# Rehoming the second half of the output-projection high weights, with matching changes to the conversion slots and the first gate-weight loads

A Trainium2 kernel in raw Bass, reviewed for correctness before it was run.

## The reference

~~~python
import math
import jax, jax.numpy as jnp
from jax import lax
import numpy as np
D_MODEL = 1024
BATCH = 1
SEQ = 512
DEPTH = 1
DEC_BATCH = 1
DEC_SEQ = 256
PAST_LEN = 128
MLA_HEADS = 8
MLA_NOPE_DIM = 64
MLA_ROPE_DIM = 32
MLA_V_DIM = 64
Q_LORA_RANK = 256
KV_LORA_RANK = 128
ROPE_THETA = 10000.0
DIFF_HEADS = 4
DIFF_HEAD_DIM = 64
MLA_WIDTH = MLA_HEADS * MLA_V_DIM
DIFF_WIDTH = DIFF_HEADS * 2 * DIFF_HEAD_DIM
MIX_WIDTH = MLA_WIDTH + DIFF_WIDTH
IN_SIZES = (Q_LORA_RANK, KV_LORA_RANK, MLA_ROPE_DIM, DIFF_WIDTH, DIFF_WIDTH, DIFF_WIDTH)
IN_WIDTH = Q_LORA_RANK + KV_LORA_RANK + MLA_ROPE_DIM + 3 * DIFF_WIDTH
N_EXPERTS = 16
N_GROUPS = 4
EXPERTS_PER_GROUP = N_EXPERTS // N_GROUPS
TOP_K = 2
D_FF_EXPERT = 512
Q_BLOCK = 128
LN_EPS = 1e-5
RMS_EPS = 1e-6
ALPHA = (2 * DEPTH) ** 0.25
BETA = (8 * DEPTH) ** -0.25
kernel_name = "hybrid_mla_diffattn_grouped_moe_encoder"
def layer_norm(x, g, b):
    xf = x.astype(jnp.float32)
    mu = jnp.mean(xf, axis=-1, keepdims=True)
    var = jnp.mean(jnp.square(xf - mu), axis=-1, keepdims=True)
    return ((xf - mu) * lax.rsqrt(var + LN_EPS) * g + b).astype(x.dtype)
def rms_norm(x, g, eps):
    xf = x.astype(jnp.float32)
    return (xf * lax.rsqrt(jnp.mean(jnp.square(xf), axis=-1, keepdims=True) + eps) * g).astype(x.dtype)
def rope_tables(seq):
    inv = 1.0 / (ROPE_THETA ** (jnp.arange(0, MLA_ROPE_DIM, 2, dtype=jnp.float32) / MLA_ROPE_DIM))
    ang = jnp.arange(seq, dtype=jnp.float32)[:, None] * inv[None, :]
    return jnp.cos(ang), jnp.sin(ang)
def apply_rope(x, cos, sin):
    x1, x2 = jnp.split(x.astype(jnp.float32), 2, axis=-1)
    return jnp.concatenate([x1 * cos - x2 * sin, x2 * cos + x1 * sin], axis=-1).astype(x.dtype)
def to_blocks(x):
    b, s = x.shape[0], x.shape[1]
    x = x.reshape((b, s // Q_BLOCK, Q_BLOCK) + x.shape[2:])
    return jnp.moveaxis(x, 1, 0)
def from_blocks(o):
    o = jnp.moveaxis(o, 0, 1)
    return o.reshape((o.shape[0], -1) + o.shape[3:])
def mla_attention(q_nope, q_rope, k_nope, k_rope, v):
    scale = (MLA_NOPE_DIM + MLA_ROPE_DIM) ** -0.5
    def block(args):
        qn, qr = args
        s = (jnp.einsum('bqhd,bkhd->bhqk', qn, k_nope).astype(jnp.float32)
             + jnp.einsum('bqhr,bkr->bhqk', qr, k_rope).astype(jnp.float32))
        p = jax.nn.softmax(s * scale, axis=-1).astype(v.dtype)
        return jnp.einsum('bhqk,bkhd->bqhd', p, v)
    return from_blocks(lax.map(block, (to_blocks(q_nope), to_blocks(q_rope))))
def diff_attention(q1, q2, k1, k2, v, lam):
    s_len = k1.shape[1]
    scale = DIFF_HEAD_DIM ** -0.5
    slopes = 2.0 ** (-8.0 * jnp.arange(1, DIFF_HEADS + 1, dtype=jnp.float32) / DIFF_HEADS)
    kpos = jnp.arange(s_len, dtype=jnp.float32)
    starts = jnp.arange(s_len // Q_BLOCK, dtype=jnp.float32) * Q_BLOCK
    def block(args):
        q1b, q2b, start = args
        qpos = start + jnp.arange(Q_BLOCK, dtype=jnp.float32)
        bias = -slopes[:, None, None] * jnp.abs(qpos[:, None] - kpos[None, :])[None]
        p1 = jax.nn.softmax(jnp.einsum('bqhd,bkhd->bhqk', q1b, k1).astype(jnp.float32) * scale + bias, axis=-1)
        p2 = jax.nn.softmax(jnp.einsum('bqhd,bkhd->bhqk', q2b, k2).astype(jnp.float32) * scale + bias, axis=-1)
        p = (p1 - lam * p2).astype(v.dtype)
        return jnp.einsum('bhqk,bkhd->bqhd', p, v)
    return from_blocks(lax.map(block, (to_blocks(q1), to_blocks(q2), starts)))
def token_mixer(x, layer_idx, w_in, g_q, g_kv, w_uq, w_ukv, lam_q1, lam_k1, lam_q2, lam_k2, g_sub, w_o):
    b, s, _ = x.shape
    h = x @ w_in
    offs = np.cumsum(IN_SIZES)[:-1].tolist()
    c_q, c_kv, k_rope, dq, dk, dv = jnp.split(h, offs, axis=-1)
    q = (rms_norm(c_q, g_q, RMS_EPS) @ w_uq).reshape(b, s, MLA_HEADS, MLA_NOPE_DIM + MLA_ROPE_DIM)
    q_nope, q_rope = q[..., :MLA_NOPE_DIM], q[..., MLA_NOPE_DIM:]
    kv = (rms_norm(c_kv, g_kv, RMS_EPS) @ w_ukv).reshape(b, s, MLA_HEADS, MLA_NOPE_DIM + MLA_V_DIM)
    k_nope, v_mla = kv[..., :MLA_NOPE_DIM], kv[..., MLA_NOPE_DIM:]
    cos, sin = rope_tables(s)
    q_rope = apply_rope(q_rope, cos[None, :, None, :], sin[None, :, None, :])
    k_rope = apply_rope(k_rope, cos[None], sin[None])
    o_mla = mla_attention(q_nope, q_rope, k_nope, k_rope, v_mla).reshape(b, s, MLA_WIDTH)
    dq = dq.reshape(b, s, DIFF_HEADS, 2, DIFF_HEAD_DIM)
    dk = dk.reshape(b, s, DIFF_HEADS, 2, DIFF_HEAD_DIM)
    dv = dv.reshape(b, s, DIFF_HEADS, 2 * DIFF_HEAD_DIM)
    lam_init = 0.8 - 0.6 * math.exp(-0.3 * layer_idx)
    lam = (jnp.exp(jnp.sum(lam_q1.astype(jnp.float32) * lam_k1.astype(jnp.float32)))
           - jnp.exp(jnp.sum(lam_q2.astype(jnp.float32) * lam_k2.astype(jnp.float32))) + lam_init)
    o_d = diff_attention(dq[..., 0, :], dq[..., 1, :], dk[..., 0, :], dk[..., 1, :], dv, lam)
    o_d = (rms_norm(o_d, g_sub, LN_EPS) * (1.0 - lam_init)).reshape(b, s, DIFF_WIDTH)
    return jnp.concatenate([o_mla, o_d], axis=-1) @ w_o
def grouped_moe(x, w_router, b_router, w_gate, w_up, w_down):
    b, s, d = x.shape
    xt = x.reshape(-1, d)
    scores = jax.nn.sigmoid((xt @ w_router).astype(jnp.float32))
    biased = scores + b_router.astype(jnp.float32)
    grp = biased.reshape(-1, N_GROUPS, EXPERTS_PER_GROUP)
    grp_score = jnp.sum(lax.top_k(grp, TOP_K)[0], axis=-1)
    g_idx = jnp.argmax(grp_score, axis=-1)
    in_group = (jnp.arange(N_EXPERTS) // EXPERTS_PER_GROUP)[None, :] == g_idx[:, None]
    _, e_idx = lax.top_k(jnp.where(in_group, biased, -jnp.inf), TOP_K)
    w_sel = jnp.take_along_axis(scores, e_idx, axis=-1)
    w_sel = w_sel / jnp.sum(w_sel, axis=-1, keepdims=True)
    gates = jnp.sum(jax.nn.one_hot(e_idx, N_EXPERTS, dtype=jnp.float32) * w_sel[..., None], axis=1)
    gates = gates.astype(x.dtype)
    y = jnp.zeros_like(xt)
    for e in range(N_EXPERTS):
        h = jax.nn.silu(xt @ w_gate[e]) * (xt @ w_up[e])
        y = y + gates[:, e:e + 1] * (h @ w_down[e])
    return y.reshape(b, s, d)
def trunk(x, ln0_g, ln0_b, w_in, g_q, g_kv, w_uq, w_ukv, lam_q1, lam_k1, lam_q2, lam_k2,
          g_sub, w_o, ln1_g, ln1_b, w_router, b_router, w_gate, w_up, w_down, ln2_g, ln2_b):
    x = layer_norm(x, ln0_g, ln0_b)
    for l in range(DEPTH):
        mix = token_mixer(x, l, w_in[l], g_q[l], g_kv[l], w_uq[l], w_ukv[l], lam_q1[l], lam_k1[l],
                          lam_q2[l], lam_k2[l], g_sub[l], w_o[l])
        x = layer_norm(ALPHA * x + mix, ln1_g[l], ln1_b[l])
        ffn = grouped_moe(x, w_router, b_router, w_gate[l], w_up[l], w_down[l])
        x = layer_norm(ALPHA * x + ffn, ln2_g[l], ln2_b[l])
    return x
def setup_inputs(seed: int = 0) -> dict:
    key = jax.random.key(seed)
    ks = jax.random.split(key, 26)
    def nrm(k, shape, scale):
        return jax.random.normal(k, shape, jnp.float32) * scale
    return {
        'x_prompt': nrm(ks[0], (BATCH, SEQ, D_MODEL), 1.0),
        'x_sample': nrm(ks[1], (DEC_BATCH, DEC_SEQ, D_MODEL), 1.0),
        'ln0_g': 1.0 + nrm(ks[2], (D_MODEL,), 0.01),
        'ln0_b': nrm(ks[3], (D_MODEL,), 0.01),
        'w_in': nrm(ks[4], (DEPTH, D_MODEL, IN_WIDTH), D_MODEL ** -0.5),
        'g_q': 1.0 + nrm(ks[5], (DEPTH, Q_LORA_RANK), 0.01),
        'g_kv': 1.0 + nrm(ks[6], (DEPTH, KV_LORA_RANK), 0.01),
        'w_uq': nrm(ks[7], (DEPTH, Q_LORA_RANK, MLA_HEADS * (MLA_NOPE_DIM + MLA_ROPE_DIM)), Q_LORA_RANK ** -0.5),
        'w_ukv': nrm(ks[8], (DEPTH, KV_LORA_RANK, MLA_HEADS * (MLA_NOPE_DIM + MLA_V_DIM)), KV_LORA_RANK ** -0.5),
        'lam_q1': nrm(ks[9], (DEPTH, DIFF_HEAD_DIM), 0.1),
        'lam_k1': nrm(ks[10], (DEPTH, DIFF_HEAD_DIM), 0.1),
        'lam_q2': nrm(ks[11], (DEPTH, DIFF_HEAD_DIM), 0.1),
        'lam_k2': nrm(ks[12], (DEPTH, DIFF_HEAD_DIM), 0.1),
        'g_sub': 1.0 + nrm(ks[13], (DEPTH, 2 * DIFF_HEAD_DIM), 0.01),
        'w_o': nrm(ks[14], (DEPTH, MIX_WIDTH, D_MODEL), BETA * MIX_WIDTH ** -0.5),
        'ln1_g': 1.0 + nrm(ks[15], (DEPTH, D_MODEL), 0.01),
        'ln1_b': nrm(ks[16], (DEPTH, D_MODEL), 0.01),
        'w_router': nrm(ks[17], (D_MODEL, N_EXPERTS), D_MODEL ** -0.5),
        'b_router': nrm(ks[18], (N_EXPERTS,), 0.01),
        'w_gate': nrm(ks[19], (DEPTH, N_EXPERTS, D_MODEL, D_FF_EXPERT), D_MODEL ** -0.5),
        'w_up': nrm(ks[20], (DEPTH, N_EXPERTS, D_MODEL, D_FF_EXPERT), D_MODEL ** -0.5),
        'w_down': nrm(ks[21], (DEPTH, N_EXPERTS, D_FF_EXPERT, D_MODEL), BETA * D_FF_EXPERT ** -0.5),
        'ln2_g': 1.0 + nrm(ks[22], (DEPTH, D_MODEL), 0.01),
        'ln2_b': nrm(ks[23], (DEPTH, D_MODEL), 0.01),
    }
def reference(x_prompt, x_sample, ln0_g, ln0_b, w_in, g_q, g_kv, w_uq, w_ukv, lam_q1, lam_k1,
              lam_q2, lam_k2, g_sub, w_o, ln1_g, ln1_b, w_router, b_router, w_gate, w_up, w_down,
              ln2_g, ln2_b):
    y_prompt = trunk(x_prompt, ln0_g, ln0_b, w_in, g_q, g_kv, w_uq, w_ukv, lam_q1, lam_k1, lam_q2, lam_k2,
                     g_sub, w_o, ln1_g, ln1_b, w_router, b_router, w_gate, w_up, w_down, ln2_g, ln2_b)
    y_sample = trunk(x_sample, ln0_g, ln0_b, w_in, g_q, g_kv, w_uq, w_ukv, lam_q1, lam_k1, lam_q2, lam_k2,
                     g_sub, w_o, ln1_g, ln1_b, w_router, b_router, w_gate, w_up, w_down, ln2_g, ln2_b)
    return (y_prompt, y_sample)
_drawn_inputs = setup_inputs
def setup_inputs(seed=0):
    import zlib
    import numpy as np
    out = dict(_drawn_inputs(seed))
    spreads = {}
    factors = {'g_q': 8.0,
     'g_kv': 8.0,
     'lam_q1': 3.614,
     'lam_k1': 8.0,
     'g_sub': 19.67,
     'ln1_b': 2.783,
     'ln2_g': 31.836,
     'ln2_b': 32.84,
     'lam_q2': 3.068,
     'lam_k2': 4.484}
    for name, (base, spread) in spreads.items():
        noise = np.random.default_rng([zlib.crc32(name.encode()), seed]).standard_normal(out[name].shape)
        drawn = base * np.exp(spread * noise) if base else spread * noise
        out[name] = __import__('jax').numpy.asarray(drawn.astype(out[name].dtype))
    for name, factor in factors.items():
        out[name] = (out[name] * factor).astype(out[name].dtype)
    return out
~~~

## The kernel before

This version read memory that it had not written, or went out of bounds:

~~~text
RuntimeError: Attempt to read data for sbuf tensor wo_h10_159 (id: 116) accessed memory that's potentially conflicting with
  - gbeat_258 (line 317, 
~~~

Parts that the change does not touch are left out, as marked.

~~~python
import math
import concourse.bass as bass
from concourse import mybir
F = mybir.dt.float32
FR = mybir.dt.float32r
I32 = mybir.dt.int32
ALU = mybir.AluOpType
ACT = mybir.ActivationFunctionType
AX = mybir.AxisListType.X
P = 128
D = 1024
KD = D // P
SEQ_P, SEQ_S = 512, 256
NT_P, NT_S = SEQ_P // P, SEQ_S // P
NT = NT_P + NT_S
TOK = NT * P
HEADS = 8
NOPE, ROPE, VDIM = 64, 32, 64
HALF = ROPE // 2
QK = NOPE + ROPE
QR, KVR = 256, 128
CW = QR + KVR + ROPE
DH = 4
DHD = 64
DW = DH * 2 * DHD
IN_W = CW + 3 * DW
NE, NG, EPG = 16, 4, 4
FF = 512
LN_EPS, RMS_EPS = 1e-5, 1e-6
ALPHA = 2.0 ** 0.25
LAM_INIT = 0.2
MLA_SCALE = QK ** -0.5
DIFF_SCALE = DHD ** -0.5
ALIBI_W = 2 * SEQ_P - P
SEQS = ((0, SEQ_P, NT_P), (SEQ_P, SEQ_S, NT_S))
MAX_MORE = (2 * TOK - 1) // P
MAX_TILES = NE + MAX_MORE + 1
KB = 1024
def encoder_trunk(nc, x_prompt, x_sample, ln0_g, ln0_b, w_in, g_q, g_kv, w_uq, w_ukv, lam_q1, lam_k1,
# ... lines 40 to 57 left out
    def sem(name):
        return nc.alloc_semaphore(name)
# ... lines 60 to 71 left out
    psum = [nc.alloc_psum_tensor(f"bank{i}", [P, 512], F) for i in range(8)]
# ... lines 73 to 86 left out
    wc_l = at("wc_l", 150, [P, KD, CW], FR)
    wc_h = at("wc_h", 163, [P, KD, CW], FR)
    ln_g = at("ln_g", 176, [P, D])
    ln_b = at("ln_b", 180, [P, D])
    craw = at("craw", 184, [P, NT, CW])
    dv_st = [[at(f"dv_st{i}{j}", 194 + 4 * i + 2 * j, [P, DW], FR) for j in range(2)] for i in range(2)]
    krd = at("krd", 202, [P, NT, 4, ROPE])
    kr = at("kr", 205, [P, NT, ROPE])
    ropetmp = at("ropetmp", 205.75, [P, 4, NT_P, HALF])
    junk = at("junk", 206.75, [P, QR], mybir.dt.bfloat16)
    mk_raw = at("mk_raw", 158, [P, HEADS * NOPE])
    mk_wl = at("mk_wl", 158, [P, HEADS * NOPE], FR)
    mk_wh = at("mk_wh", 160, [P, HEADS * NOPE], FR)
    mv_raw = at("mv_raw", 162, [P, HEADS * VDIM])
    mv_wl = at("mv_wl", 162, [P, HEADS * VDIM], FR)
    mv_wh = at("mv_wh", 164, [P, HEADS * VDIM], FR)
    mq_raw = [at(f"mq_raw{i}", 150 + 4 * i, [P, 2, 2, P]) for i in range(2)]
    mq_wl = [at(f"mq_wl{i}", 150 + 4 * i, [P, 2, 2, P], FR) for i in range(2)]
    mq_wh = [at(f"mq_wh{i}", 152 + 4 * i, [P, 2, 2, P], FR) for i in range(2)]
    k_h = [at(f"k_h{i}", (166, 6)[i], [P, TOK], FR) for i in range(2)]
    k_l = [at(f"k_l{i}", (169, 9)[i], [P, TOK], FR) for i in range(2)]
    q_h = [at(f"q_h{i}", (172, 12)[i], [P, TOK], FR) for i in range(2)]
    q_l = [at(f"q_l{i}", (175, 15)[i], [P, TOK], FR) for i in range(2)]
    q_raw = at("q_raw", 124, [P, SEQ_P])
    st_h = at("st_h", 118, [P, TOK], FR)
    st_l = at("st_l", 121, [P, TOK], FR)
    v_h = [at(f"v_h{i}", (132, 18)[i], [P, NT, 4 * VDIM], FR) for i in range(2)]
    v_l = [at(f"v_l{i}", (144, 24)[i], [P, NT, 4 * VDIM], FR) for i in range(2)]
    pT_h = [at(f"pT_h{x}", 178 + 16 * x, [P, SEQS[x][2], SEQS[x][1]], FR) for x in range(2)]
    pT_l = [at(f"pT_l{x}", 186 + 10 * x, [P, SEQS[x][2], SEQS[x][1]], FR) for x in range(2)]
    NME = 4
    me = [at(f"me{i}", 198 + 2 * i, [P, 512]) for i in range(NME)]
    mixM_h = at("mixM_h", 126, [P, HEADS // 2, TOK], FR)
    mixM_l = at("mixM_l", 138, [P, HEADS // 2, TOK], FR)
    mixD_h = at("mixD_h", 162, [P, DH, TOK], FR)
    mixD_l = at("mixD_l", 174, [P, DH, TOK], FR)
    dqk = [[at(f"{n}{i}", 78 + 18 * i + 3 * j, [P, TOK], FR) for j, n in enumerate(("dq_h", "dq_l", "dk_h", "dk_l"))]
           for i in range(2)]
    dvv = [[at(f"{n}{i}", 90 + 18 * i + 3 * j, [P, NT, P], FR) for j, n in enumerate(("dv_h", "dv_l"))] for i in range(2)]
    NEE = 3
    ee = [[at(f"ee{i}{m}", 114 + 4 * i + 2 * m, [P, 512]) for m in range(2)] for i in range(NEE)]
    bias_t = at("bias_t", 150, [P, ALIBI_W])
    pp = [at(f"pp{i}", 158 + 2 * i, [P, 512]) for i in range(2)]
    dpT_h = [at(f"dpT_h{i}", 198 + 4 * i, [P, 512], FR) for i in range(2)]
    dpT_l = [at(f"dpT_l{i}", 200 + 4 * i, [P, 512], FR) for i in range(2)]
    o_sb = [at(f"o_sb{i}", 206 + 0.5 * i, [P, P]) for i in range(2)]
    o_junk = at("o_junk", 207, [P, P])
    wo_h = [[at(f"wo_h{n}{c}", ((30, 34, 38, 42), (154, 186, 190, 194))[n][c], [P, D], FR) for c in range(4)] for n in range(2)]
    wo_raw = [[at(f"wo_raw{n}{c}", 46 + 16 * n + 4 * c, [P, D]) for c in range(4)] for n in range(2)]
    wo_l = [[at(f"wo_l{n}{c}", 46 + 16 * n + 4 * c, [P, D], FR) for c in range(4)] for n in range(2)]
    SCORE_BANKS = (0, 1, 7)
    NSB = len(SCORE_BANKS)
    mmax = small("mmax", [P, NSB])
    msum = small("msum", [P, NSB])
    mrec = small("mrec", [P, NSB])
    stats = small("stats", [P, 2, 2, 6])
    mv = small("mv", [P, NT, 2])
    rstd = small("rstd", [P, NT])
    ssq = small("ssq", [P, 2, NT])
    rms = small("rms", [P, 2, NT])
    lam_e = small("lam_e", [P, 2])
    lam_s = small("lam_s", [P, 2])
    negmax = small("negmax", [P, NEE, 2])
    esum = small("esum", [P, NEE, 2])
    erec = small("erec", [P, NEE, 2])
    osq = small("osq", [P, 2])
    orstd = small("orstd", [P, 2])
    xln_rows = nc.dram_tensor("xln_rows", (TOK, D), F).ap()
    dqk_rows = [nc.dram_tensor(f"dqk_{n}", (2 * DH, P, TOK), F).ap() for n in ("high", "low")]
    dv_rows = [nc.dram_tensor(f"dv_{n}", (TOK, DW), F).ap() for n in ("high", "low")]
    s_x = [sem(f"x_landed{t}") for t in range(NT)]
    s_lng, s_lnb = sem("ln_scale_landed"), sem("ln_offset_landed")
    s_wc = [sem(f"c_weights_landed{i}") for i in range(2)]
    s_wv = [sem(f"v_weights_landed{i}") for i in range(2)]
    s_const = sem("const_landed")
    CONSTS = 16 * 11
    s_ident = sem("ident_steps")
    s_var, s_rstd, s_xln, s_xst = sem("variance_ready"), sem("rstd_ready"), sem("xln_ready"), sem("xln_stored")
    s_tp, s_th, s_tl = sem("x_transposed"), sem("x_transposed_high"), sem("x_transposed_low")
    s_whigh, s_wlow_p, s_wlow_v = sem("weights_high"), sem("weights_low_gpsimd"), sem("weights_low_vector")
    s_c, s_cq = sem("c_projected"), sem("c_squared")
    s_ssq, s_rms, s_cn = sem("c_variance"), sem("c_rstd"), sem("c_normed")
    s_kr, s_krd = sem("k_rope_ready"), sem("k_rope_copies")
    s_lam = sem("lambda_parts")
    s_vst = [sem(f"dv_stored{i}") for i in range(2)]
    s_bst = sem("dqk_stored")
    s_wb = [sem(f"block_weights_landed{i}") for i in range(2)]
    s_mkv = [sem(f"mla_{n}_weights_landed") for n in "kv"]
    s_mq = [sem(f"mla_q_weights_landed{i}") for i in range(2)]
    s_f = {b: sem(f"filled_bank{b}") for b in (4, 5)}
    s_fh = {b: sem(f"filled_high{b}") for b in (4, 5)}
    s_fr = {b: sem(f"filled_released{b}") for b in (4, 5)}
    s_qh, s_ql = sem("mla_q_high"), sem("mla_q_low")
    m_sc, m_max, m_exp, m_rec, m_p = sem("mla_scores"), sem("mla_max"), sem("mla_exp"), sem("mla_reciprocal"), sem("mla_probs")
    m_pt, m_pth, m_ptl = sem("mla_probs_T"), sem("mla_probs_T_high"), sem("mla_probs_T_low")
# ... lines 182 to 186 left out
    s_pt, s_pth, s_ptl = sem("diff_probs_T"), sem("diff_probs_T_high"), sem("diff_probs_T_low")
    s_pv, s_sq, s_or = sem("diff_out"), sem("diff_out_squares"), sem("diff_out_rstd")
    s_osb, s_ot, s_oth, s_otl = sem("diff_out_normed"), sem("diff_out_T"), sem("mixD_high"), sem("mixD_low")
    s_wo = [sem(f"wo_landed{n}") for n in range(2)]
    s_o, s_y = sem("o_products"), sem("o_added")
    dve_steps = [0]
    def step(ins):
# ... lines 194 to 217 left out
    HW = D // 2
    NX = 2 * NT
# ... lines 220 to 229 left out
    BLOCK_OF = {0: 2, 1: 3, 2: 4, 4: 5, 5: 6, 6: 7}
    NEXT_BLOCK = {h - 1: b for h, b in BLOCK_OF.items() if h}
    V_SLOTS = {3 * NT + 2: 0, 3 * NT + 4: 1, 4 * NT: 2}
# ... lines 233 to 244 left out
            bank_order[5].append(("B", BLOCK_OF[h], 1))
    bank_of = {g: b for b in (4, 5) for g in bank_order[b]}
    nth = {g: i for b in (4, 5) for i, g in enumerate(bank_order[b])}
    nth_high = {g: i for b in (4, 5) for i, g in enumerate([g for g in bank_order[b] if g[0] != "Q"])}
    nth_q = {("Q", h, x): 2 * h + x for h in range(HEADS) for x in range(2)}
    def wait_filled(eng, g):
        eng.wait_ge(s_f[bank_of[g]], nth[g] + 1)
    def wait_high(eng, g):
        eng.wait_ge(s_fh[bank_of[g]], nth_high[g] + 1)
    def wait_released(eng, g):
        eng.wait_ge(s_fr[bank_of[g]], nth[g] + 1)
    def filled(g):
        bank = psum[bank_of[g]]
        if g[0] == "v":
            return bank[:], dv_st[g[1] % 2][0][:], dv_st[g[1] % 2][1][:]
        if g[0] == "V":
            vs = slice(2 * g[2], 2 * g[2] + 2)
            return bank[:].rearrange("p (t n) -> p t n", t=2), v_h[g[1]][:, vs, :], v_l[g[1]][:, vs, :]
        t0, n, _ = SEQS[g[2]]
        if g[0] == "B":
            return bank[:, 0:n], st_h[:, t0:t0 + n], st_l[:, t0:t0 + n]
        i = g[1] % 2
        r = slice(NOPE * i, NOPE * i + NOPE)
        return bank[r, 0:n], k_h[i][r, t0:t0 + n], k_l[i][r, t0:t0 + n]
    MT = HEADS * NT
    DT = DH * NT
    Z0 = MT + 1
    def mtile(g):
        h, i = g // NT, g % NT
        x = int(i >= NT_P)
        return h, x, SEQS[x][1], SEQS[x][2], i - NT_P * x
    def dtile(g):
        h, i = g // NT, g % NT
        x = int(i >= NT_P)
        return h, x, SEQS[x][1], SEQS[x][2], i - NT_P * x
    def unit_last(w):
        return (w // 2) * NT + (NT_P if w % 2 == 0 else NT) - 1
    def mla_free(h, x):
        return NT * (h - 2) + (NT_P if x == 0 else NT)
    B_PIECES = {2: (0, 0, 0, 7), 3: (0, 0, 7, 15), 5: (0, 0, 15, 17), 0: (-1, 0, 17, 24)}
    B_LATE = {0: (-1, 1, 0, 8), 1: (-1, 1, 8, 24)}
    KQ_SLOTS = {2: ("K", 0), 3: ("K", 1), 4: ("Q", 0), 5: ("Q", 1)}
    O_EARLY, O_LATE, O_ADDS_FIRST, O_ADDS_LAST = {}, {}, {}, {}
    for k in range(0, 4, 2):
        z = 3 + 3 * (k // 2)
        O_EARLY[z], O_LATE[z], O_ADDS_FIRST[z + 1] = ((k, 0, 6),), ((k, 6, 12),), k
        O_LATE[z + 1], O_EARLY[z + 2], O_ADDS_LAST[z + 2] = ((k + 1, 0, 6),), ((k + 1, 6, 12),), k + 1
    for k in range(4, 12):
        z = 9 + 2 * (k - 4)
        O_EARLY[z], O_LATE[z], O_EARLY[z + 1], O_ADDS_LAST[z + 1] = ((k, 0, 4),), ((k, 4, 8),), ((k, 8, 12),), k
    W_BANKS = (7, 4)
    ln1g_sb = at("ln1g_sb", 30, [P, D])
    ln1b_sb = at("ln1b_sb", 34, [P, D])
    ax = [at(f"ax{i}", (38, 198)[i], [P, D]) for i in range(2)]
    x1T = at("x1T", 202, [P, KD, P])
    raw = {X: [at(f"raw{X}{i}", 78 + 16 * n + 4 * i, [P, 2 * FF]) for i in range(4)] for n, X in enumerate("GUD")}
    raw_g2 = [at(f"rawG2{i}", (70, 194, 198, 202)[i], [P, 2 * FF]) for i in range(4)]
    def raw_of(X, t, i):
        return raw_g2[i] if X == "G" and isinstance(t, int) and t == 2 else raw[X][i]
    wh_ = {X: [at(f"e{X}h{i}", kb + 4 * i, [P, 2 * FF], FR) for i in range(4)] for X, kb in (("U", 6), ("D", 38), ("G", 126))}
    wl_ = {X: [at(f"e{X}l{i}", kb + 4 * i, [P, 2 * FF], FR) for i in range(4)] for X, kb in (("U", 22), ("D", 54))}
    wl_["G"] = [at(f"eGl{i}", (142, 146, 182, 186)[i], [P, 2 * FF], FR) for i in range(4)]
    x1_rows = nc.dram_tensor("x1_rows", (TOK + P, D), F).ap()
    acc_rows = nc.dram_tensor("acc_rows", (TOK + P, D), F).ap()
    cursor = [150 * KB]
    def tmp(name, shape, dt=F):
        n = 4
        for v in shape[1:]:
            n *= v
        off = cursor[0]
        cursor[0] += (n + 31) // 32 * 32
        assert cursor[0] <= 162 * KB, name
        return nc.alloc_sbuf_tensor_at(name, list(shape), dt, offset=base + off)
    BF = mybir.dt.bfloat16
    wr_sb = tmp("wr_sb", [P, KD, NE])
    br_sb = tmp("br_sb", [P, NE])
    before = tmp("before", [P, P], BF)
    ones = tmp("ones", [P, P], BF)
    i128 = tmp("i128", [P, P], BF)
    i32a = tmp("i32a", [P, P], I32)
    itile = tmp("itile", [P, MAX_TILES])
    iexp = tmp("iexp", [P, NE])
    iexp_up = tmp("iexp_up", [P, NE])
    unit = tmp("unit", [P, NE])
    prow = tmp("prow", [P, 1])
    padrow = tmp("padrow", [P, 1])
    tile_base = tmp("tile_base", [P, 2, NT])
    sg = tmp("sg", [P, NT, NE])
    bs = tmp("bs", [P, NT, NE])
    beat = tmp("beat", [P, NT * NG, EPG, EPG])
    rank = tmp("rank", [P, NT, NE])
    top2 = tmp("top2", [P, NT, NE])
    gscore = tmp("gscore", [P, NT, NG])
    gbeat = tmp("gbeat", [P, NT, NG, NG])
    grank = tmp("grank", [P, NT * NG])
# ... lines 340 to 380 left out
    s_lo = {X: sem(f"e{X}_low") for X in "GUD"}
    s_raw = {X: [sem(f"raw{X}{i}_landed") for i in range(4)] for X in "GUD"}
    def unit_src(X, e, i):
        if X == "D":
            return w_down[0, bass.ds(e, 1), i * P:(i + 1) * P, :].rearrange("a p n -> p (a n)")
        w = w_gate if X == "G" else w_up
        return w[0, bass.ds(e, 1), 2 * i * P:(2 * i + 2) * P, :].rearrange("a (c p) n -> p (a c) n", p=P)
    def unit_dst(X, i, t=0):
        dst = raw_of(X, t, i)[:]
        return dst if X == "D" else dst.rearrange("p (c n) -> p c n", c=2)
# ... lines 391 to 404 left out
    def front_sync(sp):
# ... lines 406 to 507 left out
        for t in range(NT):
            sp.dma_start(res[:, t, :], xln_rows[t * P:(t + 1) * P, :]).then_inc(s_x[t], 16)
        sp.wait_ge(s_pv, NT)
        load_diff(2)
        sp.wait_ge(s_pv, 2 * NT)
        load_diff(3)
    def front_pe(pe):
# ... lines 515 to 709 left out
        def diff_output(g):
# ... lines 711 to 717 left out
            pairs = three([(dpT_h[g % 2][:, j * P:(j + 1) * P], dpT_l[g % 2][:, j * P:(j + 1) * P],
                            vh[:, SEQS[x][0] // P + j, :], vl[:, SEQS[x][0] // P + j, :]) for j in range(nk)])
            products(out_bank(g), pairs).then_inc(s_pv, 1)
        def diff_turn_output(g):
            pe.wait_ge(s_osb, g + 1)
            nc.tensor.transpose(out_bank(g), o_sb[g % 2][:], ident[:]).then_inc(s_ot, 1)
        def o_part(k, first, end):
# ... lines 725 to 736 left out
            for c in range(4):
                hi, lo = mix_parts(n, c)
                pairs += three([(hi[:, ts], lo[:, ts], wo_h[n][c][:, ns], wo_l[n][c][:, ns])])
            for c in range(4):
                a, b = max(first, 3 * c), min(end, 3 * c + 3)
# ... lines 742 to 745 left out
            if end == 12:
                last.then_inc(s_o, 1)
        def diff_slot(z):
            if 0 <= z < DT:
# ... lines 750 to 824 left out
    def front_act(act):
# ... lines 826 to 870 left out
            elif g[0] == "K":
                if g[1] >= 2:
                    act.wait_ge(m_sc, mla_free(g[1], g[2]))
            nc.scalar.activation(hi, src, ACT.Copy, scale=scale).then_inc(s_fh[bank_of[g]], 1)
        def q_high(h, x):
            t0, n, _ = SEQS[x]
            wait_released(act, ("Q", h, x))
            if h >= 2:
                act.wait_ge(m_sc, mla_free(h, x))
            elif h == 1:
                act.wait_ge(s_xst, 16 * NT)
            nc.scalar.activation(q_h[h % 2][:, t0:t0 + n], q_raw[:, 0:n], ACT.Copy).then_inc(s_qh, 1)
        def block_weights_high(b):
            act.wait_ge(s_wb[b % 2], 16 * (b // 2 + 1))
            nc.scalar.activation(wb_h[b % 2][:], wb_raw[b % 2][:], ACT.Copy).then_inc(s_whigh, 1)
        def q_weights_high(p):
            act.wait_ge(s_mq[p % 2], 16 * (p // 2 + 1))
            nc.scalar.activation(mq_wh[p % 2][:], mq_raw[p % 2][:], ACT.Copy).then_inc(s_whigh, 1)
        def exp(g):
            n = mtile(g)[2]
            act.wait_ge(m_max, g + 1)
            wait(act, m_pt, g - NME + 1)
            if g < NME:
                act.wait_ge(s_tl, NX + 8)
                act.wait_ge(s_vst[0], 16 * NT)
                act.wait_ge(s_vst[1], 16 * NT)
            b = g % NSB
            nc.scalar.activation(me[g % NME][:, 0:n], psum[SCORE_BANKS[b]][:, 0:n], ACT.Exp, bias=mmax[:, b:b + 1],
                                 accum_out=msum[:, b:b + 1]).then_inc(m_exp, 1)
        def probs_high(g):
            h, x, n, nk, qt = mtile(g)
            act.wait_ge(m_pt, g + 1)
            if qt == 0:
                wait(act, m_pv, 2 * (h - 1) + x + 1)
            nc.scalar.activation(pT_h[x][:, :, qt * P:(qt + 1) * P], psum[2 + g % 2][:, 0:n].rearrange("p (j q) -> p j q", q=P),
                                 ACT.Copy).then_inc(m_pth, 1)
        def mix_high(w):
            h, x = w // 2, w % 2
            t0, n, _ = SEQS[x]
            r = slice(VDIM * (h % 2), VDIM * (h % 2) + VDIM)
            act.wait_ge(m_pv, w + 1)
            nc.scalar.activation(mixM_h[r, h // 2, t0:t0 + n], psum[6][r, 0:n], ACT.Copy).then_inc(m_mh, 1)
        def wo_high(n, c):
            act.wait_ge(s_wo[n], 64)
            if n:
                act.wait_ge(m_ptl, MT)
                act.wait_ge(m_pv, 2 * HEADS)
            nc.scalar.activation(wo_h[n][c][:], wo_raw[n][c][:], ACT.Copy).then_inc(s_whigh, 1)
        def mla_slot(s):
            h, i = s // NT, s % NT
            if s < MT:
                probs_high(s)
            if i == 0 and h:
                mix_high(2 * h - 2)
            if i == 2 and h:
                mix_high(2 * h - 1)
            if s + 3 < MT:
                exp(s + 3)
            if s >= MT:
                return
            if i == 0 and 1 <= h < HEADS - 1:
                q_high(h + 1, 1)
            if i in (1, 2) and h - 1 in BLOCK_OF:
                high(("B", BLOCK_OF[h - 1], i - 1))
            if i in (3, 4) and h + 2 < HEADS:
                high(("K", h + 2, i - 3))
            if i == 5 and h + 2 < HEADS:
                q_high(h + 2, 0)
            if s - 1 in V_SLOTS:
                high(("V", 1, V_SLOTS[s - 1]))
            if i == 4 and h in NEXT_BLOCK:
                block_weights_high(NEXT_BLOCK[h])
            if i == 5 and h in (0, 2):
                q_weights_high(2 + h // 2)
        def diff_exp(g, m):
            act.wait_ge(s_bias, 2 * g + m + 1)
            e = ee[g % NEE][m][:, 0:dtile(g)[2]]
            nc.scalar.activation(e, e, ACT.Exp, scale=-1.0, bias=negmax[:, g % NEE, m:m + 1],
                                 accum_out=esum[:, g % NEE, m:m + 1]).then_inc(s_exp, 1)
        def diff_probs_high(g):
            n = dtile(g)[2]
            act.wait_ge(s_pt, g + 1)
            wait(act, s_pv, g - 1)
            nc.scalar.activation(dpT_h[g % 2][:, 0:n], turned_probs[:, 0:n], ACT.Copy).then_inc(s_pth, 1)
        def diff_squares(g):
            act.wait_ge(s_pv, g + 1)
            wait(act, s_sq, g)
            nc.scalar.activation(o_junk[:], out_bank(g), ACT.Square, scale=P ** -0.5,
                                 accum_out=osq[:, g % 2:g % 2 + 1]).then_inc(s_sq, 1)
        def diff_normed(g):
            act.wait_ge(s_or, 2 * g + 2)
            wait(act, s_ot, g - 1)
            nc.scalar.activation(o_sb[g % 2][:], out_bank(g), ACT.Copy, scale=orstd[:, g % 2:g % 2 + 1]).then_inc(s_osb, 1)
        def diff_mix_high(g):
            h, i = g // NT, g % NT
            act.wait_ge(s_ot, g + 1)
            nc.scalar.activation(mixD_h[:, h, i * P:(i + 1) * P], out_bank(g), ACT.Copy, scale=gsub_col[:]).then_inc(s_oth, 1)
        def diff_slot(z):
            if 2 <= z < DT + 2:
                diff_squares(z - 2)
            if 3 <= z < DT + 3:
                diff_mix_high(z - 3)
            if 0 <= z < DT:
                diff_probs_high(z)
            if 0 <= z + 3 < DT:
                diff_exp(z + 3, 0)
            if 2 <= z < DT + 2:
                diff_normed(z - 2)
            if 0 <= z + 3 < DT:
                diff_exp(z + 3, 1)
            if -2 <= z < 2:
                wo_high(0, z + 2)
            if 15 <= z < 19:
                wo_high(1, z - 15)
        x_high(0)
        c_weights_high(0)
        c_weights_high(1)
        v_weights_high(0)
        v_weights_high(1)
        x_high(1)
        v_weights_high(2)
        v_weights_high(3)
        c_out(0)
        for t in range(2, NT):
            x_high(t)
            c_out(t - 1)
            if t == 2:
                high(("v", 0))
            if t == 3:
                high(("v", 1))
                act.wait_ge(s_lam, 1)
                nc.scalar.activation(lam_e[:], lam_s[:], ACT.Exp).then_inc(s_lam, 1)
            if t == 4:
                block_weights_high(0)
            if t == 5:
                high(("v", 2))
        c_out(5)
        block_weights_high(1)
        high(("v", 3))
        for p in range(4):
            c_high(p)
        high(("v", 4))
        act.wait_ge(s_mkv[0], 16)
        nc.scalar.activation(mk_wh[:], mk_raw[:], ACT.Copy).then_inc(s_whigh, 1)
        q_weights_high(0)
        act.wait_ge(s_mkv[1], 16)
        nc.scalar.activation(mv_wh[:], mv_raw[:], ACT.Copy).then_inc(s_whigh, 1)
        q_weights_high(1)
        high(("v", 5))
        for p in range(4, 8):
            c_high(p)
        high(("B", 0, 0))
        high(("B", 0, 1))
        high(("K", 0, 0))
        high(("K", 0, 1))
        q_high(0, 0)
        q_high(0, 1)
        high(("V", 0, 0))
        high(("V", 0, 1))
        high(("K", 1, 0))
        exp(0)
# ... lines 1032 to 1147 left out
    def front_dve(dve):
# ... lines 1149 to 1249 left out
        def mla_slot(s):
# ... lines 1251 to 1271 left out
            if s - 1 in V_SLOTS:
                low(("V", 1, V_SLOTS[s - 1]))
        def wo_low(n, c):
            wait_whigh(dve, ("o", 4 * n + c))
            nc.vector.tensor_tensor(wo_l[n][c][:], wo_raw[n][c][:], f32(wo_h[n][c][:]), ALU.subtract).then_inc(s_wlow_v, 1)
        def diff_biased(g):
            h, x, n, _, qt = dtile(g)
# ... lines 1279 to 1289 left out
                nc.vector.tensor_tensor_reduce(out=ee[g % NEE][m][:, 0:n], in0=psum[diff_banks(g)[m]][:, 0:n],
                                               in1=bias_t[:, lo:lo + n], scale=-1.0, scalar=3.0e38, op0=ALU.add,
                                               op1=ALU.min, accum_out=negmax[:, g % NEE, m:m + 1]).then_inc(s_bias, 1)
        def diff_reciprocals(g):
            dve.wait_ge(s_exp, 2 * g + 2)
            nc.vector.reciprocal(erec[:, g % NEE, :], esum[:, g % NEE, :]).then_inc(s_rec, 1)
        def diff_probs(g):
            n = dtile(g)[2]
            dve.wait_ge(s_e2, g + 1)
            wait(dve, s_pt, g - 1)
            nc.vector.scalar_tensor_tensor(out=pp[g % 2][:, 0:n], in0=ee[g % NEE][0][:, 0:n], scalar=erec[:, g % NEE, 0:1],
                                           in1=ee[g % NEE][1][:, 0:n], op0=ALU.mult, op1=ALU.subtract).then_inc(s_p, 1)
        def diff_probs_low(g):
            n = dtile(g)[2]
            dve.wait_ge(s_pth, g + 1)
            nc.vector.tensor_tensor(dpT_l[g % 2][:, 0:n], turned_probs[:, 0:n], f32(dpT_h[g % 2][:, 0:n]),
                                    ALU.subtract).then_inc(s_ptl, 1)
        def diff_mix_low(g):
            h, i = g // NT, g % NT
            dve.wait_ge(s_oth, g + 1)
            ts = slice(i * P, (i + 1) * P)
            nc.vector.scalar_tensor_tensor(out=mixD_l[:, h, ts], in0=out_bank(g), scalar=gsub_col[:],
                                           in1=f32(mixD_h[:, h, ts]), op0=ALU.mult, op1=ALU.subtract).then_inc(s_otl, 1)
        def o_first(k):
            t, hf = k // 2, k % 2
            ns = slice(hf * HW, (hf + 1) * HW)
            dve.wait_ge(s_o, k + 1)
            dve.wait_ge(s_x[t], 32)
            nc.vector.scalar_tensor_tensor(out=res[:, t, ns], in0=res[:, t, ns], scalar=ALPHA, in1=psum[3][:],
                                           op0=ALU.mult, op1=ALU.add).then_inc(s_y, 1)
        def diff_slot(z):
            if z in O_ADDS_FIRST:
                o_first(O_ADDS_FIRST[z])
            if 3 <= z < DT + 3:
                diff_mix_low(z - 3)
            if 0 <= z + 3 < DT:
                diff_biased(z + 3)
            if 0 <= z + 1 < DT:
                diff_probs(z + 1)
            if 0 <= z < DT:
                diff_probs_low(z)
            if 0 <= z + 2 < DT:
                diff_reciprocals(z + 2)
            if z in O_ADDS_LAST:
                o_first(O_ADDS_LAST[z])
            if -1 <= z < 3:
                wo_low(0, z + 1)
            if 16 <= z < 20:
                wo_low(1, z - 16)
        ln_stats(0)
        ln_scale(0)
        ln_shift(0)
        x_low(0)
        ln_stats(1)
        ln_scale(1)
        wait_whigh(dve, ("c", 1))
        nc.vector.tensor_tensor(wc_l[:, 4:8, :], wc_raw[:, 4:8, :], f32(wc_h[:, 4:8, :]), ALU.subtract).then_inc(s_wlow_v, 1)
        ln_shift(1)
        ln_stats(2)
        x_low(1)
        ln_scale(2)
        ln_shift(2)
        for i in range(4):
            cs = slice(2 * i, 2 * i + 2)
            wait_whigh(dve, ("v", i))
            nc.vector.tensor_tensor(wv_l[:, cs, :], wv_raw[:, cs, :], f32(wv_h[:, cs, :]), ALU.subtract).then_inc(s_wlow_v, 1)
        c_variance(0)
        for t in range(2, NT):
            x_low(t)
            if t + 1 < NT:
                ln_stats(t + 1)
                ln_scale(t + 1)
            c_normed(t - 2)
            if t + 1 < NT:
                ln_shift(t + 1)
            c_variance(t - 1)
            if t != 4:
                low(("v", (0, 1, None, 2)[t - 2]))
            if t == 2:
                dve.wait_ge(s_const, CONSTS)
                lv = lam_in[:].rearrange("p (a b) n -> p a b n", b=2)
                then(nc.vector.tensor_tensor(lam_prod[:], lv[:, :, 0, :], lv[:, :, 1, :], ALU.mult))
                nc.vector.reduce_sum(lam_s[:], lam_prod[:], axis=AX).then_inc(s_lam, 1)
            if t == 4:
                dve.wait_ge(s_lam, 2)
                then(nc.vector.tensor_tensor(lam_col[:], lam_e[:, 0:1], lam_e[:, 1:2], ALU.subtract))
                nc.vector.tensor_scalar_add(lam_col[:], lam_col[:], LAM_INIT).then_inc(s_lam, 1)
                dve.wait_ge(s_const, CONSTS)
                nc.vector.tensor_scalar_mul(gsub_col[:], gsub_col[:], 1.0 - LAM_INIT)
            if t == NT - 1:
                rotate(0)
        c_normed(4)
        c_variance(5)
        c_normed(5)
        rotate(1)
        low(("v", 3))
        c_low(0)
        c_low(1)
        c_low(2)
        c_low(3)
        low(("v", 4))
        low(("v", 5))
        for p in range(4, 8):
            c_low(p)
        low(("B", 0, 0))
        low(("B", 0, 1))
        low(("K", 0, 0))
        low(("K", 0, 1))
        q_rotated(0, 0)
        q_rotated(0, 1)
        low(("V", 0, 0))
        low(("V", 0, 1))
        low(("K", 1, 0))
        maximum(0)
        low(("K", 1, 1))
        q_rotated(1, 0)
        maximum(1)
        reciprocal(0)
        low(("V", 0, 2))
        q_rotated(1, 1)
        maximum(2)
        reciprocal(1)
        low(("B", 1, 0))
        for s in range(MT + 3):
            if s == 1:
                low(("B", 1, 1))
            mla_slot(s)
            if s >= Z0 - 4:
                diff_slot(s - Z0)
        for z in range(MT + 3 - Z0, DT + 4):
            diff_slot(z)
    with nc.Block() as block:
        @block.sync
        def _(sp):
            front_sync(sp)
            sp.wait_ge(s_pv, 3 * NT)
            for i in range(4):
                sp.dma_start(unit_dst("G", i), unit_src("G", 0, i)).then_inc(s_raw["G"][i], 16)
            sp.wait_ge(s_o, 12)
            sp.dma_start(ln1g_sb[:], bcast(ln1_g[0], D)).then_inc(s_ln1w, 16)
            sp.dma_start(ln1b_sb[:], bcast(ln1_b[0], D)).then_inc(s_ln1w, 16)
            sp.wait_ge(s_pv, DT)
            sp.dma_start(wr_sb[:], w_router.rearrange("(c p) n -> p c n", p=P)).then_inc(s_rt, 16)
            sp.dma_start(br_sb[:], bcast(b_router, NE)).then_inc(s_rt, 16)
            for X in "UD":
                for i in range(4):
                    sp.dma_start(unit_dst(X, i), unit_src(X, 0, i)).then_inc(s_raw[X][i], 16)
            sp.wait_ge(s_zrow, 1)
            sp.dma_start(x1_rows[TOK:TOK + P, :], ax[1][:]).then_inc(s_zst, 16)
            sp.dma_start(acc_rows[TOK:TOK + P, :], ax[1][:]).then_inc(s_zst, 16)
            for t in range(NT):
                sp.wait_ge(s_x1, t + 1)
                sp.dma_start(x1_rows[t * P:(t + 1) * P, :], res[:, t, :]).then_inc(s_x1st, 16)
                sp.wait_ge(s_ax, t + 1)
                sp.dma_start(acc_rows[t * P:(t + 1) * P, :], ax[t % 2][:]).then_inc(s_stored[t % 2], 16)
            sp.wait_ge(s_zst, 32)
            for i in range(2):
                sp.wait_ge(s_stored[i], 16 * (NT // 2))
            sp.wait_ge(s_x1st, 16 * NT)
            for i in range(4):
                sp.wait_ge(s_lo["G"], i + 1)
                sp.dma_start(unit_dst("G", i), unit_src("G", 1, i)).then_inc(s_raw["G"][i], 16)
            sp.wait_ge(s_o, 24)
            sp.wait_ge(s_log, NT)
            for i in range(4):
                sp.wait_ge(s_raw["G"][i], 32)
                sp.dma_start(unit_dst("G", i, 2), unit_src("G", 2, i)).then_inc(s_raw["G"][i], 16)
        @block.tensor
        def _(pe):
            front_o_part = front_pe(pe)
            def turn_x1(t):
                pe.wait_ge(s_x1, t + 1)
                pe.wait_ge(s_bias, 2 * DT)
                wait(pe, s_x1e, 2 * t)
                for hf in range(2):
                    for j in range(4):
                        c = 4 * hf + j
                        last = nc.tensor.transpose(psum[hf][:, j * P:(j + 1) * P], res[:, t, c * P:(c + 1) * P], ident[:])
                    last.then_inc(s_x1t, 1)
            def logits(t):
                pe.wait_ge(s_x1e, 2 * t + 2)
                pe.wait_ge(s_rt, 32)
                pe.wait_ge(s_y, 12)
                for c in range(KD):
                    last = nc.tensor.matmul(psum[2][:, t * NE:(t + 1) * NE], x1T[:, c, :], wr_sb[:, c, :],
                                            start=(c == 0), stop=(c == KD - 1))
                last.then_inc(s_log, 1)
            for k in range(16, 18):
                front_o_part(k, 0, 12)
            turn_x1(0)
            for t in range(3, NT):
                front_o_part(12 + 2 * t, 0, 12)
                front_o_part(13 + 2 * t, 0, 12)
                logits(t - 3)
                turn_x1(t - 2)
# ... lines 1485 to 1510 left out
        def _(act):
            front_act(act)
            def high0(X, units):
                for i in units:
                    act.wait_ge(s_raw[X][i], 16)
                    nc.scalar.activation(wh_[X][i][:], raw[X][i][:], ACT.Copy).then_inc(s_hi[X], 1)
            act.wait_ge(s_zst, 32)
            for t in range(NT):
                if t == NT - 1:
                    act.wait_ge(s_o, 24)
                    high0("G", range(3))
                act.wait_ge(s_x1, t + 1)
# ... lines 1523 to 1542 left out
        def _(pool):
# ... lines 1544 to 1549 left out
            front_pool(pool)
            pool.wait_ge(s_pv, DT)
            nc.gpsimd.memset(ax[1][:], 0.0).then_inc(s_zrow, 1)
            done(nc.gpsimd.memset(before[:], 1.0))
# ... lines 1554 to 1584 left out
        def _(dve):
            front_dve(dve)
            dve.wait_ge(s_ln1w, 32)
            for t in range(NT):
                for hf in range(2):
                    k = 12 + 2 * t + hf
                    ns = slice(hf * HW, (hf + 1) * HW)
                    dve.wait_ge(s_o, k + 1)
                    nc.vector.tensor_tensor(res[:, t, ns], res[:, t, ns], psum[W_BANKS[k % 2]][:], ALU.add).then_inc(s_y, 1)
                dve.wait_ge(s_y, 12 + 2 * t + 1)
# ... lines 1595 to 1763 left out
    with nc.Block() as block:
        @block.sync
        def _(sp):
            def load(X, t):
                e = sp.value_load(tile_expert[0:1, bass.ds(t, 1)], min_val=0, max_val=NE - 1)
                for i in range(4):
                    sp.wait_ge(s_lo[X], 4 * t + i - 3)
                    sp.dma_start(unit_dst(X, i), unit_src(X, e, i)).then_inc(s_raw[X][i], 16)
            for X in "UD":
                for i in range(4):
                    sp.wait_ge(s_lo[X], i + 1)
                    sp.dma_start(unit_dst(X, i), unit_src(X, 1, i)).then_inc(s_raw[X][i], 16)
            load("U", 2)
            for i in range(4):
                sp.wait_ge(s_raw["G"][i], 48)
                sp.wait_ge(s_lo["G"], 4 + i + 1)
                sp.dma_start(unit_dst("G", i), unit_src("G", 3, i)).then_inc(s_raw["G"][i], 16)
            load("D", 2)
            count = sp.value_load(n_more_sb[0:1, 0:1], min_val=0, max_val=MAX_MORE) + NE
# ... lines 1783 to 1851 left out
        def _(act):
            def high(X, t, units=range(4)):
                for i in units:
                    wait(act, s_raw[X][i], 16 * t + 16)
                    wait(act, s_used[X], used0[X] + 4 * t + i - 3)
                    nc.scalar.activation(wh_[X][i][:], raw_of(X, t, i)[:], ACT.Copy).then_inc(s_hi[X], 1)
# ... lines 1858 to 2055 left out
_INS = ["x_prompt", "x_sample", "ln0_g", "ln0_b", "w_in", "g_q", "g_kv", "w_uq", "w_ukv", "lam_q1", "lam_k1",
        "lam_q2", "lam_k2", "g_sub", "w_o", "ln1_g", "ln1_b", "w_router", "b_router", "w_gate", "w_up",
        "w_down", "ln2_g", "ln2_b"]
def kernel(**inputs):
# ... lines 2060 to 2065 left out
    for name, a in [(n, laid[n]) for n in _INS] + list(tables().items()):
        arrays[f"in_{name}"] = np.ascontiguousarray(a)
        args[name] = nc.dram_tensor(f"in_{name}", arrays[f"in_{name}"].shape, F, kind="ExternalInput").ap()
    for name, n in (("y_prompt", SEQ_P), ("y_sample", SEQ_S)):
        args[name] = nc.dram_tensor(name, (1, n, D), F, kind="ExternalOutput").ap()
# ... lines 2071 to 2074 left out
~~~

## The change

The high parts of the second four `w_o` chunks should no longer share SBUF with the router's temporaries at 150–162 KB. Three chunks move to 186, 190 and 194 KB. The fourth goes to 90 KB, in the V buffers of differential-attention slot 0 once head 2 has finished with them. That chunk's conversion therefore moves to later slots on ScalarE and VectorE, and the expert-0 gate piece that lands at 90 KB is loaded only after all 24 output products are done.

~~~diff
--- before.py
+++ after.py
@@ -130,9 +130,9 @@
     dpT_h = [at(f"dpT_h{i}", 198 + 4 * i, [P, 512], FR) for i in range(2)]
     dpT_l = [at(f"dpT_l{i}", 200 + 4 * i, [P, 512], FR) for i in range(2)]
     o_sb = [at(f"o_sb{i}", 206 + 0.5 * i, [P, P]) for i in range(2)]
     o_junk = at("o_junk", 207, [P, P])
-    wo_h = [[at(f"wo_h{n}{c}", ((30, 34, 38, 42), (154, 186, 190, 194))[n][c], [P, D], FR) for c in range(4)] for n in range(2)]
+    wo_h = [[at(f"wo_h{n}{c}", ((30, 34, 38, 42), (186, 190, 194, 90))[n][c], [P, D], FR) for c in range(4)] for n in range(2)]
     wo_raw = [[at(f"wo_raw{n}{c}", 46 + 16 * n + 4 * c, [P, D]) for c in range(4)] for n in range(2)]
     wo_l = [[at(f"wo_l{n}{c}", 46 + 16 * n + 4 * c, [P, D], FR) for c in range(4)] for n in range(2)]
     SCORE_BANKS = (0, 1, 7)
     NSB = len(SCORE_BANKS)
@@ -288,8 +288,9 @@
     for k in range(0, 4, 2):
         z = 3 + 3 * (k // 2)
         O_EARLY[z], O_LATE[z], O_ADDS_FIRST[z + 1] = ((k, 0, 6),), ((k, 6, 12),), k
         O_LATE[z + 1], O_EARLY[z + 2], O_ADDS_LAST[z + 2] = ((k + 1, 0, 6),), ((k + 1, 6, 12),), k + 1
+    WO_SLOTS = {15: 0, 16: 1, 17: 2, 21: 3}
     for k in range(4, 12):
         z = 9 + 2 * (k - 4)
         O_EARLY[z], O_LATE[z], O_EARLY[z + 1], O_ADDS_LAST[z + 1] = ((k, 0, 4),), ((k, 4, 8),), ((k, 8, 12),), k
     W_BANKS = (7, 4)
@@ -914,8 +915,10 @@
             act.wait_ge(s_wo[n], 64)
             if n:
                 act.wait_ge(m_ptl, MT)
                 act.wait_ge(m_pv, 2 * HEADS)
+            if (n, c) == (1, 3):
+                act.wait_ge(s_pv, 3 * NT)
             nc.scalar.activation(wo_h[n][c][:], wo_raw[n][c][:], ACT.Copy).then_inc(s_whigh, 1)
         def mla_slot(s):
             h, i = s // NT, s % NT
             if s < MT:
@@ -979,10 +982,10 @@
             if 0 <= z + 3 < DT:
                 diff_exp(z + 3, 1)
             if -2 <= z < 2:
                 wo_high(0, z + 2)
-            if 15 <= z < 19:
-                wo_high(1, z - 15)
+            if z in WO_SLOTS:
+                wo_high(1, WO_SLOTS[z])
         x_high(0)
         c_weights_high(0)
         c_weights_high(1)
         v_weights_high(0)
@@ -1333,10 +1336,10 @@
             if z in O_ADDS_LAST:
                 o_first(O_ADDS_LAST[z])
             if -1 <= z < 3:
                 wo_low(0, z + 1)
-            if 16 <= z < 20:
-                wo_low(1, z - 16)
+            if z - 1 in WO_SLOTS:
+                wo_low(1, WO_SLOTS[z - 1])
         ln_stats(0)
         ln_scale(0)
         ln_shift(0)
         x_low(0)
@@ -1422,9 +1425,9 @@
         @block.sync
         def _(sp):
             front_sync(sp)
             sp.wait_ge(s_pv, 3 * NT)
-            for i in range(4):
+            for i in range(3):
                 sp.dma_start(unit_dst("G", i), unit_src("G", 0, i)).then_inc(s_raw["G"][i], 16)
             sp.wait_ge(s_o, 12)
             sp.dma_start(ln1g_sb[:], bcast(ln1_g[0], D)).then_inc(s_ln1w, 16)
             sp.dma_start(ln1b_sb[:], bcast(ln1_b[0], D)).then_inc(s_ln1w, 16)
@@ -1433,8 +1436,10 @@
             sp.dma_start(br_sb[:], bcast(b_router, NE)).then_inc(s_rt, 16)
             for X in "UD":
                 for i in range(4):
                     sp.dma_start(unit_dst(X, i), unit_src(X, 0, i)).then_inc(s_raw[X][i], 16)
+            sp.wait_ge(s_o, 24)
+            sp.dma_start(unit_dst("G", 3), unit_src("G", 0, 3)).then_inc(s_raw["G"][3], 16)
             sp.wait_ge(s_zrow, 1)
             sp.dma_start(x1_rows[TOK:TOK + P, :], ax[1][:]).then_inc(s_zst, 16)
             sp.dma_start(acc_rows[TOK:TOK + P, :], ax[1][:]).then_inc(s_zst, 16)
             for t in range(NT):
~~~

## The check

The check is the build for the chip, then a run in the instruction-level simulator with its race detector on. The run must end, and the outputs must be finite and agree with the reference within bounds. The ways it can end:

A. it passes
B. a data race: two accesses to the same memory (SBUF, PSUM or DRAM) that nothing orders, a PSUM bank conflict among them
C. a semaphore race: a wait that different increments can meet, or an increment or clear that is not ordered with a wait and can change what the wait sees
D. deadlock or hang: instructions wait on each other for ever, whether the build finds the cycle, the simulator stops, or the run times out
E. NaN or inf turns up in an output or on the way
F. wrong values: finite, but they differ from the reference by more than the check allows
G. a read of memory that was never written or still holds another tile's data, or an access out of bounds
H. the build refuses the kernel: no space, an operand or instruction that the hardware rules do not allow, or a check of the builder such as low-precision accumulation
I. the chip stops the program with an error

## The review, before the run

**Memory, new homes.**
- `wo_h[1][0..2]` cover 186–198 KB. That was `pT_l[0]` (186–194), `pT_h[1]` (194–196) and `pT_l[1]` (196–198). `wo_high` still waits for `m_ptl >= MT` and `m_pv >= 2 * HEADS`, so their readers are finished. `mixD_l` ends at 186 and `dpT_h` begins at 198. Safe.
- The router cursor runs from 150 to 162 KB, and no `wo_h` chunk lies there now. The old fault is closed.
- `wo_h[1][3]` covers 90–94 KB, over `dv_h0` (90–93) and `dv_l0` (93–96). Slot 0 last serves head 2, tiles 12–17. The added `act.wait_ge(s_pv, 3 * NT)` waits for 18 outputs, so it covers them. `rawU0` starts at 94. Safe.
- `rawG3` also lies at 90–94. Its load now follows `s_o >= 24`, after every PE read of the chunk. VectorE's read in `wo_low` comes before PE's use. Safe as to data.
- `wl_["G"]` at 186 and `raw_g2` at 194 come after the 24 products, as before.

**Slots.**
- ScalarE converts chunk 3 at z = 21, where `diff_squares(19)` has already needed `s_pv >= 20`. The new wait costs nothing there.
- VectorE follows at z = 22, and its loop runs to z = 27. The order of chunks is still 0, 1, 2, 3, so counts on `s_whigh` and `s_wlow_v` keep their meaning.
- Product k = 11 ends at PE slot 24, so the second-half products (k >= 12) come after the conversion.

**The sync queue.** This is the place that deserves the least trust. The new `sp.wait_ge(s_o, 24)` stands before `sp.wait_ge(s_zrow, 1)` and the two zero-row stores that raise `s_zst` to 32. It therefore delays everything behind it on that in-order queue. Following who needs those stores:

1. ScalarE runs `act.wait_ge(s_zst, 32)` before its loop over t, because `ax[1]` is the source of the zero rows. Nothing in that loop runs until SP has issued both stores.
2. PE runs products 16–17 and `turn_x1(0)`. At t = 3 it runs products 18 and 19 and then `logits(0)`, which begins with `pe.wait_ge(s_x1e, 2)`. At that point `s_o` is 20.
3. `s_x1e` counts evictions of the turned x1 from PSUM banks 0 and 1 into `x1T`. GpSimd cannot read PSUM, as the Trainium skill's PSUM page says, so ScalarE or VectorE does this. The code is not shown. ScalarE's loop, which waits on `s_x1` per tile, is the natural owner, since VectorE carries the residual adds.
4. Products 22 and 23, which bring `s_o` to 24, come after `logits(0)`, `turn_x1(1)`, `logits(1)` and `turn_x1(2)`.

The cycle is then: SP waits for `s_o` 24, PE holds at `s_o` 20 for `s_x1e`, ScalarE waits for `s_zst`, and `s_zst` waits for SP. Before the change the zero stores needed only GpSimd's memset after `s_pv >= DT`, so the ring was open. Placing the late G3 load after the zero stores and before the row loop would keep it open.

The way out is VectorE doing all the evictions. PE would then reach 24 without ScalarE's loop, and SP would merely be late. The x1 rows stay in `res`, so late stores lose nothing.

**Other checks.** `s_rt` and `s_ln1w` are raised by loads issued before the new wait. `s_raw["G"][3]` still gets 16 per load, in the same order. Shapes, dtypes and arithmetic are unchanged, so numerics should match if the run ends.

Chances: A 9%, B 3%, C 1%, D 82%, E 0.5%, F 1%, G 2.5%, H 0.5%, I 0.5%.

Forecast: D.

## The result

The version deadlocked.

~~~text
DeadlockException: Deadlock detected!
simulate(): machine quiescent with 15 timeline(s) still parked — deadlock:
  core 0 I-3302: parked on SemWait { wait: SyncWait { sync_type: semaphore, id: 189, ant_name: Some("x1T_ready"), wait_mode: sem_ge_imm, wait_value: Some(2), wait_reg: None }, receive_overhead_ns: 12 }
  core 0 I-4493: parked on SemWait { wait: SyncWait { sync_type: semaphore, id: 196, ant_name: Some("zero_rows_stored"), wait_mode: sem_ge_imm, wait_value: Some(32), wait_reg: None }, receive_overhead_ns: 4 }
  core 0 I-475: parked on SemWait { wait: SyncWait { sync_type: semaphore, id: 181, ant_name: Some("o_products"), wait_mode: sem_ge_imm, wait_value: Some(24), wait_reg: None }, receive_overhead_ns: 0 }
  core 0 I-4961: parked on SemWait { wait: SyncWait { sync_type: semaphore, id: 114, ant_name: Some("variance_ready"), wait_mode: sem_ge_imm, wait_value: Some(11), wait_reg: None }, receive_overhead_ns: 35 }
  core 0 I-4963: parked on DeviceAcquire { device: Engine { engine: Pool, component: WAIT_STAGE }, role: OTHER, parts: DeviceParts { mask: 65535, mode: 0 } }
  core 0 I-4965: parked on DeviceAcquire { device: Engine { engine: Pool, component: WAIT_STAGE }, role: OTHER, parts: DeviceParts { mask: 65535, mode: 0 } }
  core 0 I-4968: parked on DeviceAcquire { device: Engine { engine: Pool, component: WAIT_STAGE }, role: OTHER, parts: DeviceParts { mask: 65535, mode: 0 } }
  core 0 I-6133: parked on SemWait { wait: SyncWait { sync_type: semaphore, id: 181, ant_name: Some("o_products"), wait_mode: sem_ge_imm, wait_value: Some(21), wait_reg: None }, receive_overhead_ns: 7 }
  core 0 I-6135: parked on DeviceAcquire { device: Engine { engine: DVE, component: WAIT_STAGE }, role: OTHER, parts: DeviceParts { mask: 65535, mode: 0 } }
  core 0 I-6137: parked on DeviceAcquire { device: Engine { engine: DVE, component: WAIT_STAGE }, role: OTHER, parts: DeviceParts { mask: 65535, mode: 0 } }
  core 0 I-6139: parked on DeviceAcquire { device: Engine { engine: DVE, component: WAIT_STAGE }, role: OTHER, parts: DeviceParts { mask: 65535, mode: 0 } }
  core 0 I-6141: parked on DeviceAcquire { device: Engine { engine: DVE, component: WAIT_STAGE }, role: OTHER, parts: DeviceParts { mask: 65535, mode: 0 } }
  core 0 I-6143: parked on DeviceAcquire { device: Engine { engine: DVE, component: WAIT_STAGE }, role: OTHER, parts: DeviceParts { mask: 65535, mode: 0 } }
  core 0 I-6144: parked on DeviceAcquire { device: Engine { engine: DVE, component: WAIT_STAGE }, role: OTHER, parts: DeviceParts { mask: 65535, mode: 0 } }
[cut]
~~~

## The repair

A later version passed the same check. Against the failing version:

~~~diff
--- before.py
+++ after.py
@@ -1431,24 +1431,25 @@
             sp.wait_ge(s_o, 12)
             sp.dma_start(ln1g_sb[:], bcast(ln1_g[0], D)).then_inc(s_ln1w, 16)
             sp.dma_start(ln1b_sb[:], bcast(ln1_b[0], D)).then_inc(s_ln1w, 16)
             sp.wait_ge(s_pv, DT)
             sp.dma_start(wr_sb[:], w_router.rearrange("(c p) n -> p c n", p=P)).then_inc(s_rt, 16)
             sp.dma_start(br_sb[:], bcast(b_router, NE)).then_inc(s_rt, 16)
             for X in "UD":
                 for i in range(4):
                     sp.dma_start(unit_dst(X, i), unit_src(X, 0, i)).then_inc(s_raw[X][i], 16)
-            sp.wait_ge(s_o, 24)
-            sp.dma_start(unit_dst("G", 3), unit_src("G", 0, 3)).then_inc(s_raw["G"][3], 16)
             sp.wait_ge(s_zrow, 1)
             sp.dma_start(x1_rows[TOK:TOK + P, :], ax[1][:]).then_inc(s_zst, 16)
             sp.dma_start(acc_rows[TOK:TOK + P, :], ax[1][:]).then_inc(s_zst, 16)
             for t in range(NT):
+                if t == NT - 1:
+                    sp.wait_ge(s_o, 24)
+                    sp.dma_start(unit_dst("G", 3), unit_src("G", 0, 3)).then_inc(s_raw["G"][3], 16)
                 sp.wait_ge(s_x1, t + 1)
                 sp.dma_start(x1_rows[t * P:(t + 1) * P, :], res[:, t, :]).then_inc(s_x1st, 16)
                 sp.wait_ge(s_ax, t + 1)
                 sp.dma_start(acc_rows[t * P:(t + 1) * P, :], ax[t % 2][:]).then_inc(s_stored[t % 2], 16)
             sp.wait_ge(s_zst, 32)
             for i in range(2):
                 sp.wait_ge(s_stored[i], 16 * (NT // 2))
             sp.wait_ge(s_x1st, 16 * NT)
             for i in range(4):
~~~

## Which parts matter

Each of these was run through the same check:

- only the part of the repair at lines 1440 to 1441 (from `sp.wait_ge(s_o, 24)`) of the failing version: deadlocked, as before
- only the part of the repair at lines 1446 to 1446 (from `sp.wait_ge(s_x1, t + 1)`) of the failing version: deadlocked, as before

## Why

**The lines at fault.** The change put `sp.wait_ge(s_o, 24)` and the expert-0 load of gate piece 3 into the sync queue ahead of `sp.wait_ge(s_zrow, 1)` and the two zero-row stores. Those stores raise `s_zst` to 32. In the version before the change, no wait on `s_o` at 24 stood before them.

**The ring, each engine in code order.**

- The sync queue is parked at `sp.wait_ge(s_o, 24)`, and the zero-row stores come after it. The message has `o_products` waiting for 24. The second sync wait for 24 lies beyond `sp.wait_ge(s_zst, 32)`, so the parked one is the new line.
- ScalarE is parked at `act.wait_ge(s_zst, 32)`, before its loop over `t`. The message has `zero_rows_stored` waiting for 32.
- TensorE has run products 16 and 17, `turn_x1(0)`, and products 18 and 19 at its loop's `t = 3`. It then stands in `logits(0)` at `pe.wait_ge(s_x1e, 2 * t + 2)`, which asks for 2. The message has `x1T_ready` waiting for 2. Products 20 to 23 follow at `t = 4` and `t = 5`.
- With products 0 to 19 done, `s_o` is 20, so the sync queue's 24 cannot be reached.

So the sync queue waits for TensorE's products, TensorE waits for evictions of the turned x1, ScalarE waits for the zero-row stores, and those stores stand behind the sync queue's own wait. No engine can take the first step.

**The other parked engines are downstream.** VectorE waits for `o_products` at 21. That is `dve.wait_ge(s_o, k + 1)` with k = 12 + 2·4 + 0 = 20, so `t = 4`, `hf = 0`, and it confirms that `s_o` is 20. GpSimd waits for `variance_ready` at 11. Its code is left out, but a variance that VectorE has not yet reached fits. The `DeviceAcquire` entries queue behind these two waits.

**The repair.** It removes the early wait and load and places the same pair in the row loop at `t == NT - 1`. The zero-row stores and the row stores of tiles 0 to 4 then come first. To bring `s_o` to 24, TensorE needs `logits(0)`, `turn_x1(1)`, `logits(1)` and `turn_x1(2)` before products 22 and 23. All of that can proceed once ScalarE is past `s_zst`.

This is a cure and not a silencing. The wait for 24 is kept, because `rawG3` and `wo_h13` both start at 90 KB.

**The part runs.** Both parts are needed.

- Inserting the late pair alone leaves the early wait in place, so the same ring stands.
- Deleting the early pair alone also deadlocked. Its message is not shown. By reading, expert 0's piece 3 is then never loaded. At `i = 3` at the latest the sync queue waits for `s_lo["G"]` to reach 4. That needs piece 3 converted, which needs `s_raw["G"][3]` at 16, and the next load that raises it stands directly after that wait.

**What has no part in it.** The new `wo_h` addresses, `WO_SLOTS` and the `s_pv` wait on ScalarE stay as they are in the version that passed.

**Not settled.** The lines that raise `s_x1e` and `s_lo["G"]` are left out. That ScalarE raises `s_x1e` is inferred from the parked set and from the repair. The declarations of `s_x1e` and `s_zst` are also left out and were matched by wait value and place.

## On a chip

Yes, the program would hang on a chip too: each engine runs its own instruction stream in order (TensorE's early weight loads aside), and these semaphore waits can never be met whatever the timing. The Trainium skill's page on debugging hangs names unsatisfiable semaphore waits as a cause of kernel hangs, which end in a runtime timeout; no chip run is shown.

## The review in hindsight

The review was right, and its letter matched. The step that decided it was to ask what stands behind the new wait in the sync queue, then who needs those stores: "It therefore delays everything behind it on that in-order queue." It placed TensorE at `logits(0)` with `s_o` at 20 and ScalarE at `act.wait_ge(s_zst, 32)`. The message bears out both, and VectorE's wait for 21 confirms the count.

It also named the one assumption it could not close, that ScalarE does the evictions, and said what would follow otherwise. The parked set fits that assumption.

One sentence holds but could be tighter: it says ScalarE's loop is held "until SP has issued both stores". `s_zst` reaches 32 when both stores have completed, which is later. The ring is the same either way.

Its proposed place for the load, after the zero stores and before the row loop, is not run. The repair put the load inside the loop's last trip.

## What to carry to other kernels

When a wait is added to an in-order queue, list everything behind it on that queue, not only the transfer it protects, and follow each of those to the engine that needs it. If that engine must act before the awaited count can be reached, the ring is closed. Count what the producer has raised where it stops: here 20 of 24. When such a load is moved, keep the load itself, since deleting the pair without re-adding it also deadlocked.
